# A change to a kernel

A Trainium2 kernel in raw Bass. Each change is traced through the code before it is run; then its result is given, and at the end why.

## The inputs

From the reference program:

~~~python
D_MODEL = 1024
BATCH = 1
SEQ = 256
DEPTH = 2
CHUNK = 64
MIX_WIDTH = D_MODEL
RWKV_HEADS = 8
RWKV_HEAD_DIM = 64
RWKV_WIDTH = RWKV_HEADS * RWKV_HEAD_DIM
DECAY_LORA = 64
ICL_LORA = 64
GATE_LORA = 128
RWKV_IN = 3 * RWKV_WIDTH + DECAY_LORA + ICL_LORA + GATE_LORA
RET_HEADS = 4
RET_QK_DIM = 64
RET_V_DIM = 128
RET_QK_WIDTH = RET_HEADS * RET_QK_DIM
RET_V_WIDTH = RET_HEADS * RET_V_DIM
RET_IN = 2 * RET_QK_WIDTH + 2 * RET_V_WIDTH
PROJ_WIDTH = RWKV_IN + RET_IN
D_FF = 2816
ROPE_BASE = 10000.0
NORM_EPS = 1e-6
LN_X_EPS = 64e-5
HEAD_DIM = 64
A_Q_HEADS = 8
A_KV_HEADS = 2
A_GROUP = A_Q_HEADS // A_KV_HEADS
WINDOW = 128
BLOCK = 128
ROPE_THETA = 500000.0
ROPE_DIM = HEAD_DIM // 4
A_WIDTH = A_Q_HEADS * HEAD_DIM
KV_WIDTH = A_KV_HEADS * HEAD_DIM
B_GROUPS = 8
B_GROUP_DIM = 64
B_WIDTH = B_GROUPS * B_GROUP_DIM
CHUNK_2 = 128
EVEN_IN_WIDTH = A_WIDTH + 2 * KV_WIDTH + 2 * B_WIDTH
EVEN_MIX_WIDTH = A_WIDTH + B_WIDTH
POOL_WINDOWS = (2, 4, 8, 16)
MEM_LEN = 256
def setup_inputs(seed=0):
    out = dict(first_inputs(seed))
    for name, value in second_inputs(seed + 1).items():
        if name != "x":
            out[name + "_2"] = value
    return out
def setup_inputs(seed=0):
    import zlib
    import numpy as np
    out = dict(_drawn_inputs(seed))
    spreads = {}
    factors = {'ln_x_b': 2.745,
     'l0_sinks_2': 8.0,
     'l0_sgu_ln_g_2': 2.97,
     'l0_sgu_ln_b_2': 8.0,
     'l1_ln3_b_2': 2.861}
    for name, (base, spread) in spreads.items():
        noise = np.random.default_rng([zlib.crc32(name.encode()), seed]).standard_normal(out[name].shape)
        drawn = base * np.exp(spread * noise) if base else spread * noise
        out[name] = __import__('jax').numpy.asarray(drawn.astype(out[name].dtype))
    for name, factor in factors.items():
        out[name] = (out[name] * factor).astype(out[name].dtype)
    return out
~~~

## The kernel

This version passes the check below. Parts that the changes do not touch are left out, as marked.

~~~python
from contextlib import ExitStack
import numpy as np
import concourse.bass as bass
from concourse import mybir
F32 = mybir.dt.float32
F32R = mybir.dt.float32r
BF16 = mybir.dt.bfloat16
I32 = mybir.dt.int32
ALU = mybir.AluOpType
ACT = mybir.ActivationFunctionType
AX = mybir.AxisListType
ds = bass.ds
P = 128
D = 1024
S = 256
NT = S // P
KB = D // P
DEPTH = 2
# ... lines 19 to 31 left out
GW = 416
STEPS_FFN = FF // P
TURNS_FFN = STEPS_FFN // 2
# ... lines 35 to 47 left out
QH, HD = 8, 64
SW = 384
# ... lines 50 to 52 left out
TURNS_E = 2
# ... lines 54 to 114 left out
RSQ = 7
SPLIT_AT = (0, 1, 2, 1)
CR = 2
ORDER = (3, 4, 1, 2, 0, 5, 6, 7)
MIX_SLOT = (2, 0, 1)
NORMS = 3 * DEPTH + 1
SHIFTS = 5
def both_blocks(nc, A, out):
    ctx = ExitStack()
    with ctx:
        def sb(name, shape, dt=F32):
            return ctx.enter_context(nc.sbuf_tensor(name, shape, dt))
        def sem(name):
            return ctx.enter_context(nc.semaphore(name))
        PS = ctx.enter_context(nc.psum_tensor("PS", [P, 8, 512], F32))
# ... lines 130 to 132 left out
        xn = sb("xn", [P, NT, D])
# ... lines 134 to 139 left out
        gain = sb("gain", [P, 2, D])
# ... lines 141 to 152 left out
        root = sb("root", [P, NT])
# ... lines 154 to 161 left out
        RA = sb("RA", [P, 5376])
# ... lines 163 to 187 left out
        mu = RA[:, 3584:5376]
# ... lines 189 to 217 left out
        Sc = h2[:, 3584:6656].rearrange("p (h n) -> p h n", h=QH)
# ... lines 219 to 235 left out
        srow = pf[:, 1844:1860]
        den = pf[:, 1860:1876]
# ... lines 238 to 245 left out
        iota, before, ones = (rt_tab[:, c0:c0 + P] for c0 in (R_IOTA, R_BEFORE, R_ONE))
# ... lines 247 to 273 left out
        gain_in = [sem(f"gain_in{n}") for n in range(2)]
        norm_done = sem("norm_done")
# ... lines 276 to 286 left out
        used = [sem(f"{m}_used") for m in ("gate", "up", "down")]
# ... lines 288 to 291 left out
        root_spread = sem("root_spread")
# ... lines 293 to 302 left out
        vec = sem("vec")
        setup = sem("setup")
        param_in = sem("param_in")
        ln_in = sem("ln_in")
        zero_row = sem("zero_row")
        shift_in = [sem(f"shift_in{n}") for n in range(SHIFTS)]
# ... lines 309 to 326 left out
        cumi_psum = sem("cumi_psum")
# ... lines 328 to 358 left out
        hid_turned = sem("hid_turned")
        swT_ready = sem("swT_ready")
        sc_psum = sem("sc_psum")
# ... lines 362 to 372 stand in the diff
        gate_read = sem("gate_read")
        xs_psum = sem("xs_psum")
        xe_asked = sem("xe_asked")
# ... lines 376 to 415 left out
        def hold(eng, signal, value):
            eng.wait_ge(signal, value)
            eng.sem_inc(paces[eng.engine], 1)
# ... lines 419 to 429 left out
        def _(sp):
            sp.dma_start(x[:], A["x"][0].rearrange("(t p) d -> p t d", p=P)).then_inc(start_in, 16)
            sp.dma_start(tab[:], A["tables"][:, 0:T_RES]).then_inc(start_in, 16)
# ... lines 433 to 444 left out
            def ffn_load(wg, wu, wd, l, t0, chunks=None):
                def turn_load(g, chunks=None):
                    for j in range(2):
                        cols = ds((2 * g + j) * P, P)
# ... lines 449 to 464 left out
            with sp.Fori(0, DEPTH) as l:
                w_in = A["w_in"][l].rearrange("(k p) n -> p k n", p=P)
                ffn_load(A["ffn1_w_gate"], A["ffn1_w_up"], A["ffn1_w_down"], l, 2 * TURNS_FFN * l)
                sp.dma_start(mu, A["shift_mu"][l].partition_broadcast(P)).then_inc(param_in, 16)
                for n, name in enumerate(("w0", "a0", "k_k", "k_a")):
                    sp.dma_start(par[:, n], A[name][l].partition_broadcast(P)).then_inc(param_in, 16)
                sp.dma_start(par[:, 4], A["r_k"][l].rearrange("h n -> (h n)").partition_broadcast(P)).then_inc(param_in, 16)
                sp.dma_start(WL[0:64], A["w_lora_up"][l]).then_inc(param_in, 16)
                sp.dma_start(WL[64:128], A["a_lora_up"][l]).then_inc(param_in, 16)
                sp.dma_start(GL, A["g_lora_up"][l]).then_inc(param_in, 16)
                sp.dma_start(dist, A["tables"][:, T_DIST:T2].rearrange("p (h n) -> p h n", h=RETH)).then_inc(param_in, 16)
                steps_split(2 * STEPS_FFN * l + STEPS_FFN)
                for n in range(8):
                    cols = slice(ORDER[n] * GW, (ORDER[n] + 1) * GW)
# ... lines 479 to 484 left out
                sp.dma_start(par[:, 0], A["ln_x_w"][l].partition_broadcast(P)).then_inc(ln_in, 16)
                sp.dma_start(par[:, 1], A["ln_x_b"][l].partition_broadcast(P)).then_inc(ln_in, 16)
# ... lines 487 to 489 left out
            sp.dma_start(gain[:, 0], A["final_norm"].partition_broadcast(P)).then_inc(gain_in[0], 16)
# ... lines 491 to 521 left out
            for l in range(DEPTH):
# ... lines 523 to 529 left out
                else:
# ... lines 531 to 533 left out
                    sp.dma_start(pool_t.rearrange("p g t n -> p (g t n)"), A["tables"][:, T_POOL:T3]).then_inc(pool_in, 16)
# ... lines 535 to 547 left out
                for e in range(ND):
                    at_e = ds(sp.value_load(eid_i[0:1, e:e + 1], min_val=0, max_val=NE - 1), 1)
                    for tt in range(TURNS_E):
                        for j in range(2):
                            turn = t0 + TURNS_E * e + tt
                            cols = slice((2 * tt + j) * P, (2 * tt + j + 1) * P)
# ... lines 554 to 577 left out
            sp.wait_ge(norm_done, 3 * DEPTH + 1)
# ... lines 579 to 581 left out
        def _(pool):
            pool.wait_ge(setup, 3)
            def rsqrt(n, c0, c1, dst=rs_out):
                pool.wait_ge(rs_asked, n + 1)
                nc.gpsimd.tensor_tensor(dst[:, c0:c1], rs_in[:, c0:c1], neg_half[:, c0:c1], ALU.pow).then_inc(rs_given, 1)
            with pool.Fori(0, DEPTH) as l:
                for n in range(2):
                    rsqrt(RSQ * l + n, 0, NT, root)
                nc.gpsimd.memset(prev[0:1, 0], 0.0).then_inc(zero_row, 1)
# ... lines 591 to 609 left out
            with pool.Fori(RSQ * DEPTH + 2, RSQ * DEPTH + 8) as n:
                rsqrt(n, 0, NT)
        @block.scalar
        def _(act):
            def turn_rows(r, dst):
                for b in (0, 2):
                    act.wait_ge(xT_psum, 4 * r + b + 1)
                    nc.scalar.activation(dst[:, 2 * b:2 * b + 2, :], PS[:, 4 + b, :], ACT.Copy).then_inc(xT_act, 2)
            def turn_split(r):
                for b in range(4):
                    act.wait_ge(xT_psum, 4 * r + b + 1)
                    nc.scalar.activation(xTh[:, 2 * b:2 * b + 2, :].rearrange("p k s -> p (k s)"), PS[:, 4 + b, :], ACT.Copy).then_inc(xT_act, 1)
            def turn_scaled(r, gains):
                for b in range(4):
                    act.wait_ge(xT_psum, 4 * r + b + 1)
                    for i in range(2):
                        k = 2 * b + i
                        last = nc.scalar.activation(xTh[:, k, :], PS[:, 4 + b, i * S:(i + 1) * S], ACT.Copy, scale=gains[:, k:k + 1])
                    last.then_inc(xT_act, 1)
            def squares():
                for t in range(NT):
# ... lines 631 to 637 stand in the diff
                    if m == 1:
                        act.wait_ge(used[2], 2 * turn + 1)
                    split(m, turn, 0)
            def split_chunk(n4, c, width):
                act.wait_ge(chunk_in[c], 16 * n4 + 16)
                act.wait_ge(chunk_used, 4 * n4 + c + (3 if c % 2 else 1))
                nc.scalar.activation(whi[:, SPLIT_AT[c], 0:2 * width], raw[:, c // 2, c % 2, 0:2 * width], ACT.Copy).then_inc(chunk_hi, 1)
            def step(turn, j, more=True, ffn=False):
                if more:
                    for m in range(2):
                        split(m, turn + j, 1 - j)
                act.wait_ge(used[1], 2 * turn + j + 1 + 1)
# ... lines 650 to 656 stand in the diff
                        step(t0 + g, j, ffn=True)
                step(t0 + TURNS_FFN - 1, 0, ffn=True)
                step(t0 + TURNS_FFN - 1, 1, False, ffn=True)
            def experts(l):
                t0 = 4 * TURNS_FFN + ND * TURNS_E * l
                t_end = t0 + ND * TURNS_E
                n = 0
                def split_e():
                    nonlocal n
                    act.wait_ge(e_in[n % NRAW], 16 * (NC // NRAW * l + n // NRAW + 1))
                    if n < 3:
                        act.wait_ge(used[n], 2 * t_end + 1)
                    elif n >= NW:
                        act.wait_ge(e_used, NC * l + n - NW + 1)
                    nc.scalar.activation(e_w(n)[0], e_raw(n), ACT.Copy).then_inc(e_hi, 1)
# ... lines 672 to 675 left out
                def hidden_e(i):
                    act.wait_ge(eT_psum, NR * l + i + 1)
                    nc.scalar.activation(hThf[:, 0:4 * CAPS[i]], PS[:, GB, 0:4 * CAPS[i]], ACT.Copy).then_inc(eT_hi, 1)
                def out_e(i):
                    act.wait_ge(e_used, NC * l + down_end(i))
                    nc.scalar.activation(outh[0:CAPS[i]], PS[0:CAPS[i], 6:8, :].rearrange("p b n -> p (b n)"), ACT.Copy).then_inc(eo_hi, 1)
# ... lines 682 to 716 left out
            nc.scalar.activation(gainT[:], PS[:, 7, 0:3 * KB], ACT.Copy).then_inc(gain_turned, 1)
            act.wait_ge(start_in, 16 * (2 + NORMS))
            with act.Fori(0, DEPTH) as l:
# ... lines 720 to 725 left out
                def split_mix(q, width):
                    act.wait_ge(chunk_in[q % 4], 16 * (10 * l + q // 4) + 16)
                    if q == 0:
                        act.wait_ge(used[2], 2 * (t0 + TURNS_FFN))
                    if q == 2:
                        act.wait_ge(used[2], 2 * (t0 + TURNS_FFN) + 1)
                    if q > 2:
                        act.wait_ge(chunk_used, 40 * l + q + 2)
                    nc.scalar.activation(whi[:, MIX_SLOT[q % 3], 0:2 * width], raw[:, q % 4 // 2, q % 2, 0:2 * width], ACT.Copy).then_inc(chunk_hi, 1)
                def evac_in(n):
                    act.wait_ge(group_done, 10 * l + n + 1 + CR)
                    if n == 0:
                        act.wait_ge(rs_given, RSQ * l + 2)
# ... lines 739 to 742 left out
                def shift_rows(n):
                    cols = shift_cols(n)
                    act.wait_ge(group_out, 10 * l + n + 1 + CR)
                    act.dma_start(prev[1:P - 15, :, cols], proj[0:P - 16, :, cols]).then_inc(shift_in[n], 16)
                    act.dma_start(prev[P - 15:P, :, cols], proj[P - 16:P - 1, :, cols]).then_inc(shift_in[n], 16)
                    act.dma_start(prev[0:1, 1, cols], proj[P - 1:P, 0, cols]).then_inc(shift_in[n], 16)
# ... lines 749 to 754 left out
                for n in range(1, 8):
# ... lines 756 to 765 left out
                    if n == 4:
                        act.wait_ge(lT_psum, l + 1)
                        nc.scalar.activation(lT.rearrange("p b s -> p (b s)"), PS[:, 4, :], ACT.Copy).then_inc(lT_ready, 1)
# ... lines 769 to 773 left out
                    if n == 6:
                        act.wait_ge(gate_psum, l + 1)
                        nc.scalar.activation(gt[:], PS[:, 6:8, :], ACT.Copy).then_inc(g_ready, 1)
                        act.wait_ge(cumi_psum, l + 1)
                        nc.scalar.activation(W1, PS[:, 4:6, :], ACT.Exp)
                        nc.scalar.activation(W2, PS[:, 4:6, :], ACT.Exp, scale=-1.0).then_inc(exp_ready, 1)
                    if n == 7:
                        act.wait_ge(cumx_psum, l + 1)
                        nc.scalar.activation(W3, PS[:, 6:8, :], ACT.Exp)
                        nc.scalar.activation(decC[:], PS[:, 4, 0:16], ACT.Exp).then_inc(exp_ready, 1)
                evac_in(7)
                act.wait_ge(qkT_psum, l + 1)
                nc.scalar.activation(qkT.rearrange("p q t n -> p (q t n)"), PS[:, 4:6, :].rearrange("p b n -> p (b n)"),
                                     ACT.Copy).then_inc(qkT_ready, 1)
# ... lines 788 to 790 left out
                nc.scalar.activation(xn[:, :, RW:2 * RW], PS[:, 0:2, :], ACT.Copy).then_inc(ret_oc, 1)
                for t in range(NT):
                    act.wait_ge(tr_psum, 2 * l + t + 1)
                    nc.scalar.activation(ART.rearrange("p q n -> p (q n)"), PS[:, 0:2, :].rearrange("p b n -> p (b n)"),
                                         ACT.Copy).then_inc(tr_copied, 1)
                    act.wait_ge(av_psum, 2 * l + t + 1)
                    nc.scalar.activation(AV, PS[:, 0, :], ACT.Copy).then_inc(av_ready, 1)
                    for lev in range(1, 6):
                        for hf in range(2):
# ... lines 800 to 802 left out
                            nc.scalar.activation(QM[:, 4 * hf:4 * hf + 4, :].rearrange("p h n -> p (h n)"), PS[:, 2 + hf, :],
                                                 ACT.Copy).then_inc(q_ready, 1)
                    act.wait_ge(gT_psum, 2 * l + t + 1)
                    nc.scalar.activation(tl[:, 3, t], PS[:, 1, :], ACT.Copy).then_inc(gT_ready, 1)
                    for hf in range(2):
                        rows = slice(64 * hf, 64 * hf + 64)
                        act.wait_ge(u_psum, 4 * l + 2 * t + hf + 1)
                        nc.scalar.activation(U[rows], PS[rows, 2, :], ACT.Copy).then_inc(u_ready, 1)
                    act.wait_ge(y_psum, 2 * l + t + 1)
                    nc.scalar.activation(xn[:, t, 0:RW], PS[:, 1, :], ACT.Copy).then_inc(y_ready, 1)
# ... lines 813 to 823 left out
                nc.scalar.activation(gainT[:], gainT_all[:, 3 * KB:6 * KB], ACT.Copy).then_inc(gain_turned, 1)
            def gains(k, g, b):
                act.wait_ge(norm_done, k + 1)
                act.dma_start(gain[:, 0], g.partition_broadcast(P)).then_inc(gain_in[0], 16)
                act.dma_start(gain[:, 1], b.partition_broadcast(P)).then_inc(gain_in[1], 16)
            def evac(n, dst, rooted=False):
                act.wait_ge(group_done, n + 1 + CR)
                b = 2 * (n % 2)
                if rooted:
                    for t in range(NT):
                        last = nc.scalar.activation(dst[:, t], PS[:, b + t, 0:dst.shape[2]], ACT.Copy, scale=root[:, t:t + 1])
                    last.then_inc(group_out, 1)
                    return
                nc.scalar.activation(dst, PS[:, b:b + 2, 0:dst.shape[2]] if len(dst.shape) == 3 else PS[:, b:b + 2, :], ACT.Copy)\
                    .then_inc(group_out, 1)
            def evac_turned(n, dst, j):
                act.wait_ge(group_done, n + 1 + CR)
                b = 2 * (n % 2)
                nc.scalar.activation(dst[:, 4 * j:4 * j + 4, :].rearrange("p k s -> p (k s)"), PS[:, b:b + 2, :].rearrange("p b n -> p (b n)"),
                                     ACT.Copy).then_inc(group_out, 1)
            q = 40 * DEPTH
# ... lines 845 to 850 left out
            act.wait_ge(used[2], 8 * TURNS_FFN + 1)
            split_chunks(1, W0)
            turn_scaled(8, gainT_all[:, 6 * KB:7 * KB])
            squares()
# ... lines 855 to 861 stand in the diff
                    for j in range(4):
                        split_chunks(4 if j < 3 else 2, W0)
                        if j == 0:
                            act.wait_ge(rs_given, RSQ * DEPTH + 1)
# ... lines 866 to 871 stand in the diff
                    act.wait_ge(group_out, n + CR)
                    nc.scalar.activation(hid[:, :, 768:1792], hid[:, :, 768:1792], ACT.Gelu_apprx_tanh).then_inc(hid_act, 1)
                else:
# ... lines 875 to 879 left out
                if l == 0:
                    q += 16
                    for j in range(2):
                        evac_turned(n + j, kT, j)
# ... lines 884 to 901 stand in the diff
                else:
                    split_chunks(2, S)
# ... lines 904 to 911 left out
                gains(3 * l + 1, A[f"l{l}_ln2_g_2"], A[f"l{l}_ln2_b_2"])
# ... lines 913 to 916 left out
                nc.scalar.activation(px, px, ACT.Exp, scale=1.0 / 16).then_inc(xe_ready, 1)
                act.wait_ge(xpT_psum, l + 1)
                nc.scalar.activation(pxT.rearrange("p h m s -> p (h m s)"), PS[:, 0:4, :].rearrange("p b n -> p (b n)"), ACT.Copy)\
                    .then_inc(xpT_ready, 1)
                if l == 0:
                    nc.scalar.activation(memh[:], memT, ACT.Copy).then_inc(mem_split, 1)
# ... lines 923 to 928 left out
                nc.scalar.activation(xrh[:], x[:], ACT.Copy).then_inc(xr_split, 1)
# ... lines 930 to 932 left out
                nc.scalar.activation(lg, lg, ACT.Exp).then_inc(re_ready, 1)
# ... lines 934 to 943 left out
                for i in range(NR):
                    act.wait_ge(pickT_psum, (NR + 1) // 2 * l + i // 2 + 1)
                    nc.scalar.activation(pickT[0:CAPS[i], i], PS[0:CAPS[i], TURN_BANKS[i // 2], i % 2 * S:(i % 2 + 1) * S], ACT.Copy).then_inc(pickT_ready, 1)
                for u in range(0, UNITS, 2):
                    c0, c1 = GATHERS[u // 2 % 2]
                    act.wait_ge(gat_psum, UNITS * l + u + 1)
                    nc.scalar.activation(xgh[:, u // 4, c0:c1], PS[:, UNIT_BANKS[u % 6], 0:c1 - c0], ACT.Copy).then_inc(gat_hi, 1)
# ... lines 951 to 958 left out
        def _(dve):
# ... lines 960 to 963 left out
            dve.sem_inc(hT_ready, CR)
            for m in range(3):
                dve.sem_inc(lo_done[m], CR)
            dve.sem_inc(chunk_lo, 4)
            def rsqrt(n):
                dve.wait_ge(rs_given, n + 1)
# ... lines 970 to 972 left out
            def turn_scaled(r, gains, between=None):
                for b in range(4):
                    dve.wait_ge(xT_act, 4 * r + b + 1)
                    for i in range(2):
                        k = 2 * b + i
                        last = nc.vector.scalar_tensor_tensor(out=xTl[:, k, :], in0=PS[:, 4 + b, i * S:(i + 1) * S], scalar=gains[:, k:k + 1],
                                                              in1=xTh[:, k, :].bitcast(F32), op0=ALU.mult, op1=ALU.subtract)
                    last.then_inc(xT_dve, 1)
            def turn_rows(r, dst):
                dve.sem_inc(xn_ready, 2)
# ... lines 983 to 985 left out
            def turn_split(r):
                for b in range(4):
                    dve.wait_ge(xT_act, 4 * r + b + 1)
                    f = slice(2 * b, 2 * b + 2)
                    nc.vector.tensor_tensor(xTl[:, f, :].rearrange("p k s -> p (k s)"), PS[:, 4 + b, :],
                                            xTh[:, f, :].rearrange("p k s -> p (k s)").bitcast(F32), ALU.subtract).then_inc(xT_dve, 1)
            def split_chunk(ns, c, width):
                dve.wait_ge(chunk_hi, 4 * ns + c + 1)
                nc.vector.tensor_tensor(wlo[:, SPLIT_AT[c], 0:2 * width], raw[:, c // 2, c % 2, 0:2 * width],
                                        whi[:, SPLIT_AT[c], 0:2 * width].bitcast(F32), ALU.subtract).then_inc(chunk_lo, 1)
            def split(m, turn, j, slot=None):
# ... lines 997 to 1004 stand in the diff
                nc.vector.tensor_tensor(scaled[:, j].rearrange("p (m s) -> p m s", m=2), PS[:, 4 + j, :].rearrange("p (m s) -> p m s", m=2),
                                        root_row.unsqueeze(1).to_broadcast([P, 2, S]), ALU.mult).then_inc(gu_scaled, 1)
                dve.wait_ge(silu_ready, 2 * turn + j + 1)
                nc.vector.tensor_tensor(h32[:, j], gs[:, j], scaled[:, j, S:2 * S], ALU.mult)
                nc.vector.tensor_tensor(hTh[:, j], gs[:, j], scaled[:, j, S:2 * S], ALU.mult).then_inc(h_ready, 1)
                dve.wait_ge(h_ready, 2 * turn + j + 1)
                nc.vector.tensor_tensor(hTl[:, j], h32[:, j], hTh[:, j].bitcast(F32), ALU.subtract).then_inc(hT_ready, 1)
                split(2, turn, j, None if more else 1)
            def step(turn, j, more=True, between=None):
                if more:
                    for m in range(2):
                        split(m, turn + j, 1 - j)
                if between:
                    between()
                dve.wait_ge(silu_ready, 2 * turn + j + 1)
                nc.vector.tensor_tensor(h32[:, j], gs[:, j], PS[:, 4 + j, S:2 * S], ALU.mult)
                nc.vector.tensor_tensor(hTh[:, j], gs[:, j], PS[:, 4 + j, S:2 * S], ALU.mult).then_inc(h_ready, 1)
                dve.wait_ge(h_ready, 2 * turn + j + 1)
# ... lines 1023 to 1032 stand in the diff
                ffn_step(t0 + TURNS_FFN - 1, 1, False)
                dve.wait_ge(tile_done, n + 1)
                for t in range(NT):
                    if t:
                        dve.wait_ge(used[2], 2 * (t0 + TURNS_FFN) + 1)
# ... lines 1038 to 1043 left out
            def row(ap):
                return ap.unsqueeze(1).to_broadcast([P, NT, ap.shape[1]])
            dve.wait_ge(start_in, 16 * (2 + NORMS))
            dve.sem_inc(xn_ready, NT)
            TTop = nc.vector.tensor_tensor
            with dve.Fori(0, DEPTH) as l:
                own = chain(dve, vec, l * VEC_LAYER)
                t0 = 2 * TURNS_FFN * l
                split(0, t0, 0)
                turn_scaled(4 * l, gainT[:, 0:KB])
                split(1, t0, 0)
                ask_root(3 * l)
                ffn(own, t0, 2 * l)
                def split_mix(q, width):
                    dve.wait_ge(chunk_hi, 40 * l + q + 1)
# ... lines 1059 to 1074 stand in the diff
                turn_scaled(4 * l + 1, gainT[:, KB:2 * KB])
# ... lines 1076 to 1090 stand in the diff
                        own(TTop(kk, k_, row(par[:, 2]), ALU.mult))
                        own(TTop(tmp, kk, kk, ALU.mult))
                        own(nc.vector.tensor_reduce(rs_in[:], tmp.rearrange("p t (h n) -> p (t h) n", h=RH), AX.X, ALU.add))
                        nc.vector.tensor_scalar(rs_in[:], rs_in[:], 1e-24, None, ALU.max).then_inc(rs_asked, 1)
                    if n == 6:
# ... lines 1096 to 1098 left out
                        ta = xn[:, :, 512:768].rearrange("p t (h n) -> p t h n", h=8)
                        tb = xn[:, :, 768:1024].rearrange("p t (h n) -> p t h n", h=8)
# ... lines 1101 to 1108 left out
                        nc.vector.tensor_tensor(qk[:, :, :, 0:32], qk[:, :, :, 0:32], ta, ALU.subtract).then_inc(qk_rot, 1)
                        nc.vector.tensor_tensor(qk[:, :, :, 32:64], qk[:, :, :, 32:64], tb, ALU.add).then_inc(qk_rot, 1)
                    if n == 7:
                        rsqrt(RSQ * l + 2)
# ... lines 1113 to 1166 left out
                for t in range(NT):
# ... lines 1168 to 1215 left out
                    for hf in range(2):
# ... lines 1217 to 1220 left out
                        for b in (0, 64):
                            rows, cols = slice(b, b + 64), slice(b, b + 64)
# ... lines 1223 to 1228 left out
                        dve.sem_inc(z_state, 1)
# ... lines 1230 to 1232 left out
                dve.sem_inc(xn_ready, 2)
# ... lines 1234 to 1236 left out
                for j in range(2):
# ... lines 1238 to 1246 left out
                    dve.sem_inc(xn_ready, 1)
# ... lines 1248 to 1252 left out
            def layer_norm(k, ask, halves=False):
# ... lines 1254 to 1260 left out
                dve.wait_ge(gain_in[0], 16 * (2 + k))
# ... lines 1262 to 1264 left out
                dve.wait_ge(gain_in[1], 16 * (1 + k))
                for t in range(NT):
                    last = nc.vector.scalar_tensor_tensor(out=x[:, t], in0=x[:, t], scalar=rs_out[:, t:t + 1], in1=gain[:, 1], op0=ALU.mult, op1=ALU.add)
                last.then_inc(norm_done, 1)
                dve.wait_ge(norm_done, k + 2)
# ... lines 1270 to 1275 left out
            def turn_for_group(r, width=512):
                dve.sem_inc(xn_ready, 2)
# ... lines 1278 to 1290 left out
            def bc(ap, n):
                return ap.unsqueeze(len(ap.shape)).to_broadcast([*ap.shape, n])
            def pair(ap):
                return ap.rearrange("p (t n) -> p t n", t=NT)
            def window_attention():
                for j in range(4):
# ... lines 1297 to 1302 stand in the diff
                own(nc.vector.tensor_copy(posf, pos_i))
                a3 = ang.rearrange("p (k t n) -> p k t n", k=2, t=NT)
                for k in range(2):
                    own(TTop(a3[:, k], bc(posf, 8), inv.unsqueeze(1).to_broadcast([P, NT, 8]), ALU.mult))
# ... lines 1307 to 1322 left out
                s, c = (pair(red[:, 16 * k:16 * k + 16]).unsqueeze(2).to_broadcast([P, NT, 10, 8]) for k in range(2))
# ... lines 1324 to 1346 left out
                own(TTop(vh, vh, bc(pair(rs_out[:]), 64), ALU.mult))
                own(TTop(v, v, row(sgu_g), ALU.mult))
                TTop(v, v, row(sgu_bb), ALU.add).then_inc(vg_ready, 1)
                for h in range(QH):
                    dve.wait_ge(sc_psum, h + 1)
                    nc.vector.scalar_tensor_tensor(out=Sc[:, h], in0=PS[:, 4 + h % 4, 0:SW], scalar=HD ** -0.5, in1=swa_mask,
                                                   op0=ALU.mult, op1=ALU.add).then_inc(sc_read, 1)
                dve.wait_ge(sc_read, QH)
                SA, SB = Sc[:, :, 0:P], Sc[:, :, P:SW]
                nc.vector.tensor_reduce(mrow[:, 0:8], SA, AX.X, ALU.max)
                own(nc.vector.tensor_reduce(mrow[:, 8:16], SB, AX.X, ALU.max))
                own(TTop(pair(mrow), pair(mrow), row(sinks), ALU.max))
                TTop(SA, SA, bc(mrow[:, 0:8], P), ALU.subtract)
                TTop(SB, SB, bc(mrow[:, 8:16], 256), ALU.subtract)
                TTop(pair(srow), row(sinks), pair(mrow), ALU.subtract).then_inc(ex_asked, 1)
                dve.wait_ge(hid_turned, 2)
                TTop(sgT, PS[:, 4:6, :].rearrange("p b (g n) -> p (b g) n", g=4), tri.unsqueeze(1).to_broadcast([P, SG, P]), ALU.mult)\
                    .then_inc(sgT_ready, 1)
                dve.wait_ge(ex_ready, 1)
                nc.vector.tensor_reduce(den[:, 0:8], SA, AX.X, ALU.add)
# ... lines 1367 to 1381 stand in the diff
                own(nc.vector.tensor_reduce(mrow[:, 0:8], ps, AX.X, ALU.max))
                TTop(px, ps, bc(mrow[:, 0:8], 256), ALU.subtract).then_inc(xe_asked, 1)
                dve.wait_ge(xe_ready, l + 1)
                own(nc.vector.tensor_reduce(den[:, 0:8], px, AX.X, ALU.add))
                own(nc.vector.reciprocal(den[:, 0:8], den[:, 0:8]))
                TTop(px, px, bc(den[:, 0:8], 256), ALU.mult).then_inc(xp_ready, 1)
# ... lines 1388 to 1400 left out
            def experts(l):
# ... lines 1402 to 1408 left out
                dve.sem_inc(acc_free, 1)
                own(nc.vector.tensor_reduce(mrow[:, 0:2], pair(score), AX.X, ALU.max))
                own(TTop(pair(lg), pair(score), bc(mrow[:, 0:2], NE), ALU.subtract))
                dve.sem_inc(re_asked, 1)
                fill(1)
                dve.wait_ge(xr_split, 2 * l + 1)
                TTop(xrl[:], x[:], xrh[:].bitcast(F32), ALU.subtract).then_inc(xr_split, 1)
# ... lines 1416 to 1430 left out
                TTop(sel.rearrange("p (g j) -> p g j", j=4), sel.rearrange("p (g j) -> p g j", j=4), bc(grank, 4), ALU.mult).then_inc(routed, 1)
# ... lines 1432 to 1449 left out
                nc.vector.tensor_reduce(pair(selr), wide, AX.X, ALU.add).then_inc(routed, 1)
# ... lines 1451 to 1453 left out
                nc.vector.tensor_reduce(pair(wr), wide, AX.X, ALU.add).then_inc(routed, 1)
# ... lines 1455 to 1476 left out
                def add(e):
                    dve.wait_ge(used[2], 2 * (t0 + TURNS_E * e + TURNS_E) + 1)
# ... lines 1479 to 1484 left out
                def split_e():
                    nonlocal n
                    dve.wait_ge(e_hi, NC * l + n + 1)
                    TTop(e_w(n)[1], e_raw(n), e_w(n)[0].bitcast(F32), ALU.subtract).then_inc(e_lo, 1)
# ... lines 1489 to 1494 left out
                def hidden_e(i):
                    C = CAPS[i]
                    dve.wait_ge(eT_hi, NR * l + i + 1)
                    TTop(hTlf[:, 0:4 * C], PS[:, GB, 0:4 * C], hThf[:, 0:4 * C].bitcast(F32), ALU.subtract).then_inc(eT_lo, 1)
                def out_e(i):
                    C = CAPS[i]
                    dve.wait_ge(eo_hi, NR * l + i + 1)
                    TTop(outl[0:C], PS[0:C, 6:8, :].rearrange("p b n -> p (b n)"), outh[0:C].bitcast(F32), ALU.subtract).then_inc(eo_lo, 1)
# ... lines 1503 to 1536 left out
                for t in range(NT):
                    dve.wait_ge(y_done, NT * l + t + 1)
                    own(TTop(x[:, t], x[:, t], acc[:, t * D:(t + 1) * D], ALU.add))
# ... lines 1540 to 1551 stand in the diff
                if l == 0:
                    window_attention()
                    turn_for_group(10)
                    residual(n)
                    r = 11
                else:
# ... lines 1558 to 1560 left out
                    for j in range(2):
# ... lines 1562 to 1564 left out
                        TTop(mapT[:, bs], src, bc(pscale[:, bs], S), ALU.mult)
                        own(TTop(xTh[:, bs], src, bc(pscale[:, bs], S), ALU.mult))
                        TTop(xTl[:, bs], mapT[:, bs], xTh[:, bs].bitcast(F32), ALU.subtract).then_inc(group_out, 1)
# ... lines 1568 to 1570 left out
                layer_norm(3 * l, RSQ * DEPTH + 2 + 3 * l)
# ... lines 1572 to 1574 left out
                if l == 0:
                    dve.wait_ge(mem_split, 1)
                    TTop(meml[:], memT, memh[:].bitcast(F32), ALU.subtract).then_inc(mem_split, 1)
# ... lines 1578 to 1583 left out
                else:
                    dve.sem_inc(xn_ready, 2)
# ... lines 1586 to 1591 left out
        def _(pe):
# ... lines 1593 to 1595 left out
            for m in range(3):
                pe.sem_inc(used[m], 1)
            pe.sem_inc(chunk_used, 4)
            pe.sem_inc(group_done, CR)
            pe.sem_inc(group_out, CR)
# ... lines 1601 to 1607 left out
            def turn_x(r, halves=False):
                for part in range(2):
                    pe.wait_ge(xn_ready, 2 * r + part + 1)
# ... lines 1611 to 1617 left out
            def turn_rows(r, src=xn, wait=True):
# ... lines 1619 to 1628 left out
            def gate_up(turn, j, r=None):
                for m in range(2):
                    pe.wait_ge(lo_done[m], 2 * turn + j + 1 + CR)
                    if m == 0:
                        pe.wait_ge(hT_ready, 2 * turn + j + 1)
# ... lines 1634 to 1640 left out
                    last.then_inc(used[m], 1)
            def down(turn, j, opens=None, ends=False):
                slot = 1 if ends else 2
                pe.wait_ge(lo_done[2], 2 * turn + j + 1 + CR)
                pe.wait_ge(hT_ready, 2 * turn + j + 1 + CR)
# ... lines 1646 to 1656 left out
                last.then_inc(used[2], 1)
# ... lines 1658 to 1660 left out
            def ffn(t0, r, ask):
# ... lines 1662 to 1667 left out
                last.then_inc(root_spread, 1)
# ... lines 1669 to 1796 left out
            def group_end(n4):
                pe.wait_ge(chunk_used, 4 * n4 + 4 + 4)
                pe.sem_inc(group_done, 1)
# ... lines 1800 to 1818 left out
            with pe.Fori(0, DEPTH) as l:
# ... lines 1820 to 1823 left out
                for n in range(8):
# ... lines 1825 to 1832 left out
                    if n == 4:
                        pe.wait_ge(lT_ready, l + 1)
                        pe.wait_ge(param_in, 160 * l + 160)
# ... lines 1836 to 2001 left out
            def memory_values(n):
                nonlocal n4
                slot = n % 2
# ... lines 2005 to 2015 left out
            def group_turned(n, split, of=(xTh, xTl)):
                nonlocal n4, ns
                slot = n % 2
# ... lines 2019 to 2042 left out
            for l in range(DEPTH):
# ... lines 2044 to 2050 left out
                if l == 0:
# ... lines 2052 to 2065 left out
                    for h in range(QH):
# ... lines 2067 to 2072 left out
                    pe.wait_ge(sc_read, QH)
# ... lines 2074 to 2079 left out
                    pe.wait_ge(sgT_ready, 1)
                    pe.wait_ge(vg_ready, 1)
                    vg = hid[:, :, 1280:1792]
# ... lines 2083 to 2089 stand in the diff
                            h, b3 = 4 * half + i // 3, i % 3
                            last = nc.tensor.transpose(PS[:, 3 * half + i // 4, (i % 4) * P:(i % 4 + 1) * P], Sc[:, h, b3 * P:(b3 + 1) * P], ident)
                        last.then_inc(pT_psum, 1)
                    pe.wait_ge(pT_ready, 2)
                    pe.wait_ge(gate_read, 1)
                    for h in range(QH):
                        ks = slice(640 + 64 * (h // 4), 704 + 64 * (h // 4))
                        os_ = slice(h * HD, (h + 1) * HD)
# ... lines 2098 to 2100 left out
                    last.then_inc(pv_psum, 1)
                    turn_rows(10)
                    r = 11
                else:
# ... lines 2105 to 2113 left out
                    for j in range(2):
# ... lines 2115 to 2125 left out
                        pe.sem_inc(group_done, 1)
# ... lines 2127 to 2211 left out
~~~

## The check

Each version is built for the chip and then run in the instruction-level simulator with its race detector on. The run must end, and the outputs must be finite and agree with the reference within bounds. A version can fail by a data race, a semaphore race, a deadlock, NaN or inf, wrong values, a read of memory that it has not written, or a refusal by the build. The simulator fills memory that was never written with NaN and refuses most reads of bytes that still belong to an earlier tile.

## Change 1, to the kernel above

~~~diff
--- before.py
+++ after.py
@@ -362,11 +362,9 @@
         sc_read = sem("sc_read")
         ex_asked = sem("ex_asked")
         ex_ready = sem("ex_ready")
-        p_ready = sem("p_ready")
         pT_psum = sem("pT_psum")
         pT_ready = sem("pT_ready")
         pv_psum = sem("pv_psum")
-        pv_ready = sem("pv_ready")
         sgT_ready = sem("sgT_ready")
         vg_ready = sem("vg_ready")
         sgu_psum = sem("sgu_psum")
@@ -631,7 +629,8 @@
                     nc.scalar.activation(xn[:, t], x[:, t], ACT.Square, scale=1.0 / 32, accum_out=rs_in[:, t:t + 1]).then_inc(sq_done, 1)
             def split(m, turn, j, slot=None):
                 act.wait_ge(raw_in[m][j], 16 * turn + 16)
-                act.wait_ge(used[m], 2 * turn + j + 1)
+                if slot is None:
+                    act.wait_ge(used[m], 2 * turn + j + 1)
                 nc.scalar.activation(whi[:, m if slot is None else slot], raw[:, m, j], ACT.Copy).then_inc(hi_done[m], 1)
             def first_split(turn):
                 for m in range(2):
@@ -650,7 +649,7 @@
                 if ffn:
                     act.wait_ge(gu_scaled, 2 * turn + j + 1)
                 nc.scalar.activation(gs[:, j], scaled[:, j, 0:S] if ffn else PS[:, 4 + j, 0:S], ACT.Silu).then_inc(silu_ready, 1)
-                split(2, turn, j, 1 if ffn and not more else 2)
+                split(2, turn, j, 1 if ffn and not more else None)
             def ffn(t0):
                 with act.Fori(0, TURNS_FFN - 1) as g:
                     for j in range(2):
@@ -855,7 +854,8 @@
             act.wait_ge(par2_in, 192)
             nc.scalar.activation(rws[:, :, 0], rw, ACT.Copy).then_inc(rw_split, 1)
             for l in range(DEPTH):
-                gains(3 * l, A[f"l{l}_ln1_g_2"], A[f"l{l}_ln1_b_2"])
+                if l:
+                    gains(3 * l, A[f"l{l}_ln1_g_2"], A[f"l{l}_ln1_b_2"])
                 n = 20 + 14 * l
                 r = 10 if l == 0 else 15
                 if l == 0:
@@ -866,6 +866,7 @@
                         evac(n + j, hid[:, :, j * W0:(j + 1) * W0], True)
                         if j == 0:
                             turn_rows(9, memT)
+                    gains(3 * l, A[f"l{l}_ln1_g_2"], A[f"l{l}_ln1_b_2"])
                     n += 4
                     act.wait_ge(ang_ready, 1)
                     nc.scalar.activation(red, red, ACT.Sin).then_inc(hid_act, 1)
@@ -884,18 +885,16 @@
                     act.wait_ge(hid_turned, 1)
                     nc.scalar.activation(qT2.rearrange("p q t n -> p (q t n)"), PS[:, 4:6, :].rearrange("p b n -> p (b n)"), ACT.Copy)
                     nc.scalar.activation(kT2.rearrange("p g t n -> p (g t n)"), PS[:, 6, :], ACT.Copy).then_inc(swT_ready, 1)
+                    act.wait_ge(ex_asked, 1)
+                    nc.scalar.activation(Sc, Sc, ACT.Exp)
+                    nc.scalar.activation(srow, srow, ACT.Exp).then_inc(ex_ready, 1)
                     for j in range(2):
                         evac(n + 2 + j, vM[:, :, j * 512:(j + 1) * 512])
                     n += 4
-                    act.wait_ge(ex_asked, 1)
-                    nc.scalar.activation(Sc, Sc, ACT.Exp)
-                    nc.scalar.activation(srow, srow, ACT.Exp).then_inc(ex_ready, 1)
                     for half in range(2):
                         act.wait_ge(pT_psum, half + 1)
                         nc.scalar.activation(pTw[:, 4 * half:4 * half + 4].rearrange("p h b n -> p (h b n)"),
                                              PS[:, 3 * half:3 * half + 3, :].rearrange("p b n -> p (b n)"), ACT.Copy).then_inc(pT_ready, 1)
-                    act.wait_ge(pv_psum, 1)
-                    nc.scalar.activation(xn[:, :, 0:512], PS[:, 6:8, :], ACT.Copy).then_inc(pv_ready, 1)
                     split_chunks(2)
                     turn_split(r)
                     split_chunks(6)
@@ -997,8 +996,8 @@
                 w = m if slot is None else slot
                 dve.wait_ge(hi_done[m], 2 * turn + j + 1)
                 nc.vector.tensor_tensor(wlo[:, w], raw[:, m, j], whi[:, w].bitcast(F32), ALU.subtract).then_inc(lo_done[m], 1)
-            def ffn_step(turn, j, more=True):
-                if more:
+            def ffn_step(turn, j, more=True, ahead=False):
+                if more and not ahead:
                     for m in range(2):
                         split(m, turn + j, 1 - j)
                 dve.wait_ge(used[1], 2 * turn + j + 2)
@@ -1023,10 +1022,13 @@
                 nc.vector.tensor_tensor(hTl[:, j], h32[:, j], hTh[:, j].bitcast(F32), ALU.subtract).then_inc(hT_ready, 1)
                 split(2, turn, j)
             def ffn(own, t0, n):
-                dve.wait_ge(root_spread, 2 * n + 1)
+                for m in range(2):
+                    split(m, t0, 1)
+                dve.wait_ge(root_spread, n + 1)
                 own(nc.vector.tensor_copy(root_row, PS[:, 6, 0:S]))
-                dve.sem_inc(root_spread, 1)
-                with dve.Fori(0, TURNS_FFN - 1) as g:
+                ffn_step(t0, 0, ahead=True)
+                ffn_step(t0, 1)
+                with dve.Fori(1, TURNS_FFN - 1) as g:
                     for j in range(2):
                         ffn_step(t0 + g, j)
                 ffn_step(t0 + TURNS_FFN - 1, 0)
@@ -1059,16 +1061,19 @@
                     w = MIX_SLOT[q % 3]
                     nc.vector.tensor_tensor(wlo[:, w, 0:2 * width], raw[:, q % 4 // 2, q % 2, 0:2 * width],
                                             whi[:, w, 0:2 * width].bitcast(F32), ALU.subtract).then_inc(chunk_lo, 1)
-                def shift(n):
+                def shift(n, part):
                     cols = shift_cols(n)
-                    dve.wait_ge(shift_in[n], 48 * l + 48)
-                    if n == 0:
-                        dve.wait_ge(param_in, 160 * l + 160)
-                        dve.wait_ge(zero_row, l + 1)
                     pr, pv = proj[:, :, cols], prev[:, :, cols]
-                    own(TTop(pv, pv, pr, ALU.subtract))
-                    own(TTop(pv, pv, row(mu[:, cols]), ALU.mult))
-                    own(TTop(pr, pr, pv, ALU.add))
+                    if part == 0:
+                        dve.wait_ge(shift_in[n], 48 * l + 48)
+                        if n == 0:
+                            dve.wait_ge(param_in, 160 * l + 160)
+                            dve.wait_ge(zero_row, l + 1)
+                        own(TTop(pv, pv, pr, ALU.subtract))
+                    elif part == 1:
+                        own(TTop(pv, pv, row(mu[:, cols]), ALU.mult))
+                    else:
+                        own(TTop(pr, pr, pv, ALU.add))
                 r_, k_, v_ = (proj[:, :, n * RW:(n + 1) * RW] for n in range(3))
                 for q in range(2):
                     split_mix(q, GW)
@@ -1076,15 +1081,19 @@
                 for q in range(2, 4):
                     split_mix(q, GW)
                 ask_root(3 * l + 1)
+                during = {2: 0, 4: 2, 5: 3}
                 for n in range(1, 8):
                     for c in range(4):
                         split_mix(4 * n + c, GW)
+                        if n in during and c < 3:
+                            shift(during[n], c)
                     if n == 5:
                         dve.wait_ge(lora_out, l + 1)
                         TTop(sw, PS[:, 6:8, :], row(par[:, 0]), ALU.add).then_inc(z_ready, 1)
                         TTop(av, PS[:, 4:6, :], row(par[:, 1]), ALU.add).then_inc(z_ready, 1)
-                    if n - 1 < SHIFTS:
-                        shift(n - 1)
+                    if n == 2 or n == 5:
+                        for part in range(3):
+                            shift(1 if n == 2 else 4, part)
                     if n == 2:
                         dve.sem_inc(shifted, 1)
                     if n == 6:
@@ -1297,6 +1306,14 @@
                     split_chunks(4 if j < 3 else 2, W0)
                     if j == 0:
                         turn_rows(9, memT)
+                    if j == 1:
+                        dve.wait_ge(gain_in[0], 16)
+                        rsqrt(RSQ * DEPTH)
+                        for t in range(NT):
+                            last = nc.vector.scalar_tensor_tensor(out=x[:, t], in0=x[:, t], scalar=root[:, t:t + 1], in1=gain[:, 0],
+                                                                  op0=ALU.mult, op1=ALU.mult)
+                        last.then_inc(norm_done, 1)
+                        dve.wait_ge(norm_done, 1)
                 dve.wait_ge(par2_in, 192)
                 dve.wait_ge(rw_split, 1)
                 nc.vector.tensor_tensor(rws[:, :, 1], rw, rws[:, :, 0].bitcast(F32), ALU.subtract).then_inc(rw_split, 1)
@@ -1367,15 +1384,15 @@
                 own(nc.vector.tensor_reduce(den[:, 8:16], SB, AX.X, ALU.add))
                 own(TTop(den, den, srow, ALU.add))
                 own(nc.vector.reciprocal(den, den))
-                TTop(SA, SA, bc(den[:, 0:8], P), ALU.mult)
-                TTop(SB, SB, bc(den[:, 8:16], 256), ALU.mult).then_inc(p_ready, 1)
                 dve.wait_ge(sgu_psum, 1)
                 TTop(mixg.rearrange("p g t n -> p g (t n)"), PS[:, 6:8, :].rearrange("p b (g n) -> p (b g) n", g=4), bc(sgb, P), ALU.add)\
                     .then_inc(gate_read, 1)
                 dve.wait_ge(gate_read, 1)
                 for t in range(NT):
                     own(TTop(xn[:, t, 512:1024].rearrange("p (g n) -> p g n", g=SG), mixg[:, :, t], hid[:, t, 768:1280].rearrange("p (g n) -> p g n", g=SG), ALU.mult))
-                dve.wait_ge(pv_ready, 1)
+                dve.wait_ge(pv_psum, 1)
+                own(TTop(xn[:, :, 0:512].rearrange("p t (h n) -> p t h n", h=QH), PS[:, 6:8, :].rearrange("p t (h n) -> p t h n", h=QH),
+                         bc(pair(den), HD), ALU.mult))
             def memory_attention(l):
                 dve.wait_ge(xs_psum, l + 1)
                 ps = PS[:, 4:8, :].rearrange("p h (t n) -> p (h t) n", t=NT)
@@ -1540,12 +1557,6 @@
             split_chunks(2, W0)
             turn_scaled(8, gainT_all[:, 6 * KB:7 * KB])
             ask_root(3 * DEPTH)
-            dve.wait_ge(gain_in[0], 16)
-            rsqrt(RSQ * DEPTH)
-            for t in range(NT):
-                last = nc.vector.scalar_tensor_tensor(out=x[:, t], in0=x[:, t], scalar=root[:, t:t + 1], in1=gain[:, 0], op0=ALU.mult, op1=ALU.mult)
-            last.then_inc(norm_done, 1)
-            dve.wait_ge(norm_done, 1)
             for l in range(DEPTH):
                 n = 28 if l == 0 else 42
                 r = 10 if l == 0 else 16
@@ -2083,7 +2094,7 @@
                     for g in range(SG):
                         last = mm(PS[:, 6 + g // 4, (g % 4) * P:(g % 4 + 1) * P], sgT[:, g], vg[:, :, g * 64:(g + 1) * 64], start=True, stop=True)
                     last.then_inc(sgu_psum, 1)
-                    pe.wait_ge(p_ready, 1)
+                    pe.wait_ge(ex_ready, 1)
                     pe.wait_ge(group_out, n + CR)
                     for half in range(2):
                         for i in range(12):
~~~

### Trace

1. Hunks in order.
   - Semaphores: `p_ready` and `pv_ready` are removed.
   - ACT `split`: the `used[m]` wait applies only when `slot is None`. ACT `step`: slot 2 becomes `None`.
   - ACT second part: `gains(0)` moves behind the four `hid` groups.
   - ACT attention: Exp of `Sc` and `srow` moves before the two `vM` evacuations, and the copy of banks 6-7 to `xn` goes.
   - DVE `ffn`: two splits move ahead, `root_spread` is recounted, turn 0 is peeled.
   - DVE `shift`: split into three parts and rescheduled.
   - DVE `window_attention`: the first norm of `x` moves in at `j == 1`; the probabilities are no longer scaled, and the output is scaled by `den` from banks 6-7.
   - PE: waits `ex_ready` instead of `p_ready`.

2. Which ACT splits lose their wait? `step` calls `split(m, turn + j, 1 - j)`: three arguments, so the third is `j` and `slot` is None. With turn 0, j 0 this still waits `used[m] >= 2`. `split(2, turn, j, None)` writes slot 2 as before and keeps its wait. Only the last FFN step passes slot 1. There the write to `whi[:, 1]` needs the up matmul of that step finished, and `act.wait_ge(used[1], 2 * turn + j + 1 + 1)` stands earlier in the same `step`. With turn 10, j 1 that is 22: PE's initial 1 plus 21 counts only steps 0 to 20.

3. Correction to that count: 2*10+1+1+1 is 23, which is 1 plus all 22 steps. Slot 1's last up read is therefore complete. DVE writes `wlo[:, 1]` after `hi_done[2]` and after its own `used[1]` wait, so it is covered too. Afterwards `split_mix` waits `used[2] >= 2 * (t0 + TURNS_FFN)` for slot 2 at q 0 and one more for slot 1 at q 2. Nothing depended on the dropped wait.

4. DVE `ffn` counts. FF/P is 22 steps, so TURNS_FFN is 11. The early `split(m, t0, 1)` is the same call that `ffn_step(t0, 0)` made; `ahead=True` suppresses it, so there is no double count. Next comes `ffn_step(t0, 1)`, splitting (t0+1, 0). The loop runs g = 1..9, and the tail does turn 10. `lo_done[m]` gets one per step, as before.

5. Can the early split hang? It waits `hi_done[m] >= 2*t0+2`. ACT issues that after `used[m] >= 2*t0+2`, which is PE's step-0 gate and up. PE needs `lo_done[m] >= 2*t0+3`: CR plus the first split, already issued, and `hT_ready >= 2*t0+1`, met by CR for l 0. The root request precedes `ffn`, so Pool can serve it. No edge returns to the copy of the root row.

6. Could bank 6 be overwritten before the delayed copy? Step 1's gate/up can now run earlier, but it uses `PS[:, 4 + j]`, bank 5. Step 2 waits `hT_ready >= 3`, meaning step 0's DVE work is done, which follows the copy. Bank 6 stays out of reach in the printed lines.

7. `root_spread`: old waits were 1, 3, 5, 7 with DVE adding one each; now PE alone adds one per FFN. `tile_done, n + 1` shows n advancing by one per FFN, so waits 1, 2, 3, 4 match. PE lines around the increment are left out; no printed wait uses the DVE share.

8. Shifts. Old: shift n-1 after group n for n = 1..5. New: n=2 does shift 0 between chunks, then shift 1; n=4 does shift 2; n=5 does shift 3 between chunks, then shift 4. All five run once, each in part order 0, 1, 2, with `own` after each. None runs earlier than before, so no new wait on `shift_in` can close a cycle.

9. Are any consumers early? `shifted` is raised at n 2 after shifts 0 and 1, which hold ORDER 3 and 4, columns 1248 to 1791, including the LoRA inputs from 1536. `k_` is first read by DVE at n 6. The z requests at n 5 follow shift 3, and shift 4 still follows them as before. Shift 0 comes first, so the `param_in` and `zero_row` waits cover the rest.

10. Moved norm. It waits `gain_in[0] >= 16`. Can ACT's increment meet that wait? ACT's `gains(0)` first waits `norm_done >= 1`, which this norm raises, so only SP's load can. `layer_norm` later waits 32. `root` comes from request RSQ*DEPTH, asked before the loop, and ACT's `evac` waits for the same one; both only read it.

11. Does ACT block? It reaches `gains(0)` after groups j 0..3. DVE raises `norm_done` between j 1 and j 2, needing nothing from ACT's later part. `x` was read by squares (`ask_root` follows them) and by transposes consumed by `turn_scaled(8)`. The next printed user is `residual`, after attention. That is ordered.

12. Exp moved up. ACT waits `ex_asked`; DVE gives it after eight `sc_psum` and `sc_read`. Could PE need the `vM` evacuation before the scores? Slots are n % 2, so the `vM` groups reuse banks freed by `evac_turned` of the two `kT` groups, which precede the Exp. The wait inside `memory_values` is left out, but the printed `group_out, n + CR` stands after the `ex_ready` wait, and ACT supplies both in that order.

13. PE now transposes `Sc` after `ex_ready`, set by the `srow` Exp issued after the `Sc` Exp. The Trainium skill's PSUM page calls the ScalarE queue strict FIFO, and the increment fires on completion. DVE meanwhile only reads SA and SB, because its two in-place multiplies are gone, so there is no write against PE's read.

14. Target banks. Half 0 writes 0-2, half 1 writes 3-5. Banks 0-3 are guarded by `group_out`. Banks 4-5 were last read by the `sgT` product, and PE waits `sgT_ready`. Losing `p_ready` removes no needed order.

15. Output scaling. `PS[:, 6:8, :]` becomes [128, 2, 8, 64]; `bc(pair(den), HD)` is [128, 2, 8, 64]. `den[:, 0:8]` belongs to SA, query tile 0, and 8:16 to SB, matching t. Head h occupies `os_` = 64h. `den` already holds the reciprocal and includes the sink term, so row scaling after PV is algebraically the same. One tensor input is in PSUM, the other in SBUF, which the PSUM page allows on VectorE.

16. Order around it. PE writes banks 6-7 only after `gate_read`; DVE reads after `pv_psum`. `own` precedes the `xn_ready` increment of `turn_for_group(10)`, so PE cannot turn stale rows or reuse banks 6-7 early. `den` must live until here; the definitions of `pTw` and `mixg` are left out, so aliasing with `pf[:, 1860:1876]` cannot be checked.

17. Weighing: every new edge closes in printed lines. The riskiest new access is DVE's read of banks 6-7 with the longer-lived `den`, closed by `dve.wait_ge(pv_psum, 1)`. Residual doubt lies in the hidden `pf` aliases and hidden `root_spread` uses. The forecast is a pass.

Verdict before the run: it passes the check (chance of passing: 85 in 100).

### Result

The version passed the check. It also gave the right result on a Trainium2 chip.

## Why change 1 passed

A near version failed with a data race:

~~~text
RaceCondition: Single-core race (core 0)
WRITE(RA) without proper synchronization with prior op READ(RA) which is DVE instruction #220, but this WRITE is only synchronized with DVE instructions through #217.
Prior Instruction I-6402 : DVE TensorTensor out=[dt.float32@RA_set:[[5376, 128], [1792, 2], [1, 416]]] in=[dt.float32@RA_set:[[5376, 128], [1792, 2], [1, 416]], dt.float32@RA_set+3584:[[5376, 128], [0, 2], [1, 416]]] op=AluOpType.mult  update:S[vec]++1
Current Instruction I-3663 : ACT Activation wait:S[cumi_psum]>=R[Activation_tmp_3274] out=[dt.float32@RA_set+3328:[[5376, 128], [1, 1024]]] in=[dt.float32@PS_set+2048:[[4096, 128], [1, 1024]], 0, 1, 0] func=ActivationFunctionType.Exp 
~~~

From that version to this one:

~~~diff
--- before.py
+++ after.py
@@ -855,5 +855,6 @@
             nc.scalar.activation(rws[:, :, 0], rw, ACT.Copy).then_inc(rw_split, 1)
             for l in range(DEPTH):
-                gains(3 * l, A[f"l{l}_ln1_g_2"], A[f"l{l}_ln1_b_2"])
+                if l:
+                    gains(3 * l, A[f"l{l}_ln1_g_2"], A[f"l{l}_ln1_b_2"])
                 n = 20 + 14 * l
                 r = 10 if l == 0 else 15
@@ -866,4 +867,5 @@
                         if j == 0:
                             turn_rows(9, memT)
+                    gains(3 * l, A[f"l{l}_ln1_g_2"], A[f"l{l}_ln1_b_2"])
                     n += 4
                     act.wait_ge(ang_ready, 1)
@@ -1080,5 +1082,5 @@
                     split_mix(q, GW)
                 ask_root(3 * l + 1)
-                during = {2: 0, 4: 2, 5: 3, 6: 4}
+                during = {2: 0, 4: 2, 5: 3}
                 for n in range(1, 8):
                     for c in range(4):
@@ -1090,7 +1092,8 @@
                         TTop(sw, PS[:, 6:8, :], row(par[:, 0]), ALU.add).then_inc(z_ready, 1)
                         TTop(av, PS[:, 4:6, :], row(par[:, 1]), ALU.add).then_inc(z_ready, 1)
+                    if n == 2 or n == 5:
+                        for part in range(3):
+                            shift(1 if n == 2 else 4, part)
                     if n == 2:
-                        for part in range(3):
-                            shift(1, part)
                         dve.sem_inc(shifted, 1)
                     if n == 6:
~~~

The weakest place is the last shift. `mu = RA[:, 3584:5376]`, and the message puts ACT's Exp output, waiting on `cumi_psum`, at RA 3328 to 4351 per partition. So DVE must finish reading `mu` before that Exp. ACT and DVE are independent engines, so only semaphores order them.

The message's DVE read is a multiply over 416 columns at `mu` offset 0. That is part 1 of shift 4, since `ORDER[4]` is 0. The near version ran it at n 6 between chunk splits, through `6: 4` in `during`. DVE order there is split 24, part 0, split 25, part 1. Numbered from #217, part 1 is #220, as reported.

ACT's split 27 waits `chunk_used` at `40 * l + q + 2`. Less PE's initial 4 that is 25 chunks, so chunk 24. This likely gives "only … through #217"; ACT's calls in that loop are left out.

Here `if n == 2 or n == 5:` runs shift 4 at n 5, ahead of split 24, so the same chain covers the read. The earlier passing kernel also ran `shift(4)` at n 5. The rule comes from the message and the code; the run and the chip both passed.

The trace in hindsight. No step reached the deciding point. Step 8 says of the shifts "None runs earlier than before", which is true, but the danger was running later: step 9 checks consumers of shifted columns and never asks who overwrites `mu`. Step 2's "that is 22" is false: 2*10+1+1+1 is 23, as step 3 itself corrects. The other recounted numbers hold. Steps 7, 12 and 16 leaned on left-out lines for `root_spread`, `memory_values` and the `pf` aliases; the pass leaves no fault seen there, in the simulator or on the chip.

To carry over. When reads of a parameter buffer move later on one engine, find which other engine reuses those bytes and check that some wait which that engine passes before its write covers the moved read, counting the exact chunk the wait covers.
